# A change to a kernel

A Trainium2 kernel in raw Bass. Each change is traced through the code before it is run; then its result is given, and at the end why.

## The inputs

From the reference program:

~~~python
D_MODEL = 1024
BATCH = 1
SEQ = 512
DEPTH = 1
DEC_BATCH = 8
DEC_SEQ = 16
PAST_LEN = 1024
CHUNK = 64
GLA_BLOCK = 16
EPS = 1e-6
SSD_HEADS = 16
SSD_HEAD_DIM = 64
SSD_INNER = SSD_HEADS * SSD_HEAD_DIM
SSD_GROUPS = 2
SSD_STATE = 128
SSD_CONV = 4
SSD_CONV_DIM = SSD_INNER + 2 * SSD_GROUPS * SSD_STATE
GLA_HEADS = 4
GLA_DK = 128
GLA_DV = 256
GLA_RANK = 16
GLA_TAU = 16.0
ML_HEADS = 4
ML_DK = 256
ML_DV = 256
ML_INNER = ML_HEADS * ML_DV
FFN_HIDDEN = -(-8 * D_MODEL // (3 * 256)) * 256
IN_SPLITS = (SSD_INNER, SSD_CONV_DIM, SSD_HEADS,
             GLA_HEADS * GLA_DK, GLA_HEADS * GLA_DK, GLA_HEADS * GLA_DV,
             GLA_HEADS * GLA_DV, GLA_RANK,
             ML_HEADS * ML_DK, ML_HEADS * ML_DK, ML_INNER,
             ML_HEADS, ML_HEADS, ML_INNER,
             3 * D_MODEL)
IN_DIM = sum(IN_SPLITS)
kernel_name = 'gated_parallel_ssd_gla_mlstm_stream_step'
~~~

The reference program's inputs, by name, type and shape:

~~~text
x_prompt: float32 [1, 512, 1024]
x_sample: float32 [8, 16, 1024]
c_prompt: float32 [1, 1024]
c_sample: float32 [8, 1024]
state_ssd_conv: float32 [1, 8, 3, 1536]
state_ssd: float32 [1, 8, 16, 64, 128]
state_gla: float32 [1, 8, 4, 128, 256]
state_mlstm_c: float32 [1, 8, 4, 256, 256]
state_mlstm_n: float32 [1, 8, 4, 256]
state_mlstm_m: float32 [1, 8, 4]
w_ada: float32 [1, 1024, 6144]
b_ada: float32 [1, 6144]
g_pre_mix: float32 [1, 1024]
g_post_mix: float32 [1, 1024]
g_pre_ffn: float32 [1, 1024]
g_post_ffn: float32 [1, 1024]
w_in: float32 [1, 1024, 12840]
ssd_conv_w: float32 [1, 4, 1536]
ssd_conv_b: float32 [1, 1536]
ssd_dt_bias: float32 [1, 16]
ssd_a_log: float32 [1, 16]
ssd_d: float32 [1, 16]
ssd_norm: float32 [1, 1024]
gla_w_gate: float32 [1, 16, 512]
gla_b_gate: float32 [1, 512]
gla_norm: float32 [1, 1024]
ml_b_i: float32 [1, 4]
ml_b_f: float32 [1, 4]
ml_b_o: float32 [1, 1024]
ml_norm: float32 [1, 1024]
b_branch: float32 [1, 3072]
w_br_ssd: float32 [1, 1024, 1024]
w_br_gla: float32 [1, 1024, 1024]
w_br_ml: float32 [1, 1024, 1024]
w_out: float32 [1, 1024, 1024]
w_ffn_gate: float32 [1, 1024, 2816]
w_ffn_up: float32 [1, 1024, 2816]
w_ffn_down: float32 [1, 2816, 1024]
~~~

## The kernel

This version passes the check below. Parts that the changes do not touch are left out, as marked.

~~~python
from contextlib import ExitStack
import numpy as np
import concourse.bass as bass
from concourse import mybir
F32 = mybir.dt.float32
F32R = mybir.dt.float32r
ALU = mybir.AluOpType
ACT = mybir.ActivationFunctionType
AX = mybir.AxisListType.X
P = 128
D = 1024
KT = D // P
SEQ, DEC_B, DEC_S = 512, 8, 16
T = SEQ + DEC_B * DEC_S
# ... lines 15 to 17 left out
NSTREAM = 1 + DEC_B
# ... lines 19 to 23 left out
FF = 2816
EPS = 1e-6
NEG = -1e30
CB = 512
C_Z, C_XBC, C_DT = 0, 1024, 2560
# ... lines 29 to 95 left out
def adaln(nc, consts, c_all, w_ada, b_ada, mod):
    NCH = 6 * D // CB
    with ExitStack() as stack:
# ... lines 99 to 101 left out
        c_t = m.sb("c_t", [P, KT, NSTREAM])
        w = m.sb("w", [P, 3, KT, CB])
        bias = m.sb("bias", [NSTREAM, 6 * D])
        rows = m.sb("rows", [NSTREAM, 6 * D])
        ct_ps = m.ps("ct_ps", [P, KT, NSTREAM])
        acc = m.ps("acc", [P, 2, CB])
# ... lines 108 to 112 left out
        w_k = w_ada[0].rearrange("(k p) n -> p k n", p=P)
        with nc.Block() as block:
            @block.sync
            def _(sp):
# ... lines 117 to 119 left out
                for s in range(3):
                    sp.dma_start(w[:, s], w_k[:, :, s * CB:(s + 1) * CB]).then_inc(w_in[s], 16)
                with sp.Fori(0, NCH // 3 - 1) as i:
                    for s in range(3):
                        col = sp.snap(i * (3 * CB) + (3 + s) * CB)
                        sp.wait_ge(w_used, i * 3 + s + 1)
                        sp.dma_start(w[:, s], w_k[:, :, bass.ds(col, CB)]).then_inc(w_in[s], 16)
                sp.wait_ge(row_done, NCH + 2)
                sp.dma_start(mod, rows[:]).then_inc(stored, 16)
# ... lines 129 to 134 left out
            def _(pe):
                pe.wait_ge(silu_done, 1)
                for k in range(KT):
# ... lines 138 to 141 left out
                with pe.Fori(0, NCH // 6) as i:
                    for j in range(6):
# ... lines 144 to 146 left out
                        for k in range(KT):
                            last = nc.tensor.matmul(acc[0:NSTREAM, j % 2, :], c_t[:, k, :], w[:, s, k, :],
                                                    start=(k == 0), stop=(k == KT - 1))
                        last.then_inc(w_used, 1)
            @block.vector
            def _(dve):
# ... lines 153 to 156 left out
                with dve.Fori(0, NCH // 2) as i:
                    for j in range(2):
                        dve.wait_ge(w_used, i * 2 + j + 1)
                        at = bass.ds(i * (2 * CB) + j * CB, CB)
                        nc.vector.tensor_tensor(rows[:, at], acc[0:NSTREAM, j, :], bias[:, at],
                                                ALU.add).then_inc(row_done, 1)
def load_modulation(sp, dst, mod, part, sem, sample):
    src = mod[:, part * D:(part + 1) * D]
# ... lines 165 to 170 left out
def split_tile(nc, m, consts, act_hi, act_lo):
    tr = m.ps("tr", [P, 2, 4, P])
    tr_done, tr_hi, tr_lo = m.sem("tr_done"), m.sem("tr_hi"), m.sem("tr_lo")
    ident = consts("ident")
    def at(t, q):
        return slice(None), slice(4 * q, 4 * q + 4), slice(t * P, (t + 1) * P)
    def transpose(pe, n, rows):
        for q in range(2):
            pe.wait_ge(tr_lo, n * 2 + q + 1)
            for k in range(4):
                last = nc.tensor.transpose(tr[:, q, k, :], rows[:, (4 * q + k) * P:(4 * q + k + 1) * P], ident)
            last.then_inc(tr_done, 1)
    def hi(act, n, t):
        for q in range(2):
            act.wait_ge(tr_done, n * 2 + q + 1)
            nc.scalar.activation(act_hi[at(t, q)], tr[:, q], ACT.Copy).then_inc(tr_hi, 1)
    def lo(dve, n, t):
        for q in range(2):
            dve.wait_ge(tr_hi, n * 2 + q + 1)
# ... lines 190 to 196 stand in the diff
        squares = m.sb("squares", [P, D])
        stat = m.sb("stat", [P, 2, NT, 4])
        loaded = [m.sem("loaded0"), m.sem("loaded1")]
        stored = [m.sem("stored0"), m.sem("stored1")]
        mod_in = m.sem("mod_in")
        sum_done, mean_done, root_done = m.sem("sum_done"), m.sem("mean_done"), m.sem("root_done")
        x_free, y_done, h_done = m.sem("x_free"), m.sem("y_done"), m.sem("h_done")
        n_mod = 0
        if post is not None:
            gate_part, g_post, residual, dst = post
            res, y = m.sb("res", [P, 2, D]), m.sb("y", [P, 2, D])
            gate, gp = m.sb("gate", [P, 2, D]), m.sb("gp", [P, D])
            n_mod += 16 * (2 + DEC_B)
        if pre is not None:
            shift_part, scale_part, g_pre = pre
            h = m.sb("h", [P, 2, D])
            mods, gq = m.sb("mods", [P, 2, 2, D]), m.sb("gq", [P, D])
            transpose, hi, lo, tr_lo = split_tile(nc, m, consts, act_hi, act_lo)
            n_mod += 16 * (1 + 2 * (1 + DEC_B))
        steps = (post is not None) + (pre is not None)
        per_tile = 32 if post is not None else 16
        with nc.Block() as block:
            @block.sync
            def _(sp):
                def load(t):
                    if t >= 2:
                        sp.wait_ge(x_free, t - 1)
                    sp.dma_start(x[:, t % 2, :], source(t)).then_inc(loaded[t % 2], 16)
                    if post is not None:
                        sp.dma_start(res[:, t % 2, :], residual(t)).then_inc(loaded[t % 2], 16)
                load(0)
                if post is not None:
                    sp.dma_start(gp[:], rows_of(g_post, P)).then_inc(mod_in, 16)
                    for v in range(2):
                        load_modulation(sp, gate[:, v, :], mod, gate_part, mod_in, v == 1)
                if pre is not None:
                    sp.dma_start(gq[:], rows_of(g_pre, P)).then_inc(mod_in, 16)
                    for v in range(2):
                        for k, part in enumerate((shift_part, scale_part)):
                            load_modulation(sp, mods[:, v, k, :], mod, part, mod_in, v == 1)
                load(1)
                if st is not None:
                    st.load(sp, 0, 0, first)
                for t in range(NT):
                    if t + 2 < NT:
                        load(t + 2)
# ... lines 243 to 248 stand in the diff
            @block.scalar
            def _(act):
                def stats(n, k, src, t):
                    nc.scalar.activation(squares[:], src, ACT.Square, accum_out=stat[:, k, t, 0:1]
                                         ).then_inc(sum_done, 1)
                    act.wait_ge(mean_done, n + 1)
                    nc.scalar.activation(stat[:, k, t, 2:3], stat[:, k, t, 1:2], ACT.Sqrt).then_inc(root_done, 1)
                for t in range(NT):
                    act.wait_ge(loaded[t % 2], per_tile * (t // 2 + 1))
                    stats(steps * t, 0, x[:, t % 2, :], t)
                    if steps == 2:
                        act.wait_ge(y_done, t + 1)
# ... lines 261 to 270 stand in the diff
                    dve.drain().then_inc(tr_lo, 2)
                if st is not None:
                    dve.drain().then_inc(st.lo_done, 1)
                dve.wait_ge(mod_in, n_mod)
                for v in range(2):
                    if post is not None:
                        nc.vector.tensor_tensor(gate[:, v, :], gate[:, v, :], gp[:], ALU.mult)
                    if pre is not None:
                        nc.vector.scalar_tensor_tensor(mods[:, v, 1, :], mods[:, v, 1, :], 1.0, gq[:], ALU.add,
                                                       ALU.mult)
                dve.drain()
                def apply(n, k, dst, src, factor, addend, t, read=None):
                    dve.wait_ge(sum_done, n + 1)
                    nc.vector.tensor_scalar(stat[:, k, t, 1:2], stat[:, k, t, 0:1], 1.0 / D, EPS, ALU.mult,
                                            ALU.add).then_inc(mean_done, 1)
                    dve.wait_ge(root_done, n + 1)
                    nc.vector.reciprocal(stat[:, k, t, 3:4], stat[:, k, t, 2:3])
                    dve.drain()
                    nc.vector.scalar_tensor_tensor(dst, src, stat[:, k, t, 3:4], factor, ALU.mult, ALU.mult)
                    dve.drain()
                    return nc.vector.tensor_tensor(dst, dst, addend, ALU.add)
                for t in range(NT):
                    v, s = (0 if t < NPT else 1), t % 2
                    if post is not None:
                        if t >= 2:
                            dve.wait_ge(stored[s], 16 * (t // 2))
                        apply(steps * t, 0, y[:, s, :], x[:, s, :], gate[:, v, :], res[:, s, :], t
                              ).then_inc(y_done, 1)
                        dve.wait_ge(y_done, t + 1)
                        dve.drain().then_inc(x_free, 1)
                    if pre is not None:
                        if t >= 2:
                            dve.wait_ge(tr_lo, 2 * t)
                        n, k = (2 * t + 1, 1) if post is not None else (t, 0)
                        src = y[:, s, :] if post is not None else x[:, s, :]
                        apply(n, k, h[:, s, :], src, mods[:, v, 1, :], mods[:, v, 0, :], t).then_inc(h_done, 1)
                        if post is None:
# ... lines 308 to 317 stand in the diff
                    for t in range(NT):
                        pe.wait_ge(h_done, t + 1)
                        transpose(pe, t, h[:, t % 2, :])
class Stream:
    def __init__(self, nc, stack, tag, act_hi, act_lo):
        self.nc, self.act_hi, self.act_lo = nc, act_hi, act_lo
        m = self.m = Ctx(nc, stack, tag)
        self.extra = {}
        self.raw = m.sb("raw", [P, KT, CB])
        self.hi = m.sb("hi", [P, 2, KT, CB], F32R)
        self.lo = m.sb("lo", [P, 2, KT, CB], F32R)
        self.acc = m.ps("acc", [P, 2, CB])
        self.loaded, self.hi_done = m.sem("loaded"), m.sem("hi_done")
        self.lo_done = m.sem("lo_done")
        self.used = m.sem("used")
        self.acc_full = m.sem("acc_full")
        self.acc_read = m.sem("acc_read")
    def load(self, sp, n, s, pieces):
        if not (isinstance(n, int) and n == 0):
            sp.wait_ge(self.lo_done, snapped(sp, n + 1))
        for dst, src in pieces:
            sp.dma_start(dst, src).then_inc(self.loaded, 16)
    def split_hi(self, act, n, s, kt=KT):
        act.wait_ge(self.loaded, n * 32 + 32 + (self.extra.get(n, 0) if isinstance(n, int) else 0))
# ... lines 342 to 351 stand in the diff
        nc = self.nc
        ahi, alo = act or (self.act_hi, self.act_lo)
        n = len(kts)
        tok = slice(t * P, (t + 1) * P)
        for j, k in enumerate(kts):
            wl, wh = self.lo[:, s, k0 + k, c0:c0 + cols], self.hi[:, s, k0 + k, c0:c0 + cols]
            out = self.acc[:, u % 2, 0:cols]
            nc.tensor.matmul(out, ahi[:, k, tok], wl, start=(j == 0), stop=False)
            nc.tensor.matmul(out, alo[:, k, tok], wh, start=False, stop=False)
            last = nc.tensor.matmul(out, ahi[:, k, tok], wh, start=False, stop=(j == n - 1))
        last.then_inc(self.acc_full, 1)
    def unit_cm(self, pe, u, s, j, half):
        nc = self.nc
        tok = slice(half * HALF, (half + 1) * HALF)
        col = slice(j * P, (j + 1) * P)
        out = self.acc[:, u % 2, 0:HALF]
        for k in range(KT):
            nc.tensor.matmul(out, self.lo[:, s, k, col], self.act_hi[:, k, tok], start=(k == 0), stop=False)
            nc.tensor.matmul(out, self.hi[:, s, k, col], self.act_lo[:, k, tok], start=False, stop=False)
            last = nc.tensor.matmul(out, self.hi[:, s, k, col], self.act_hi[:, k, tok], start=False,
                                    stop=(k == KT - 1))
        last.then_inc(self.acc_full, 1)
def snapped(eng, value):
    return value if isinstance(value, int) else eng.snap(value)
def w_halves(st, w_k, col):
    h = KT // 2
    return [(st.raw[:, q * h:(q + 1) * h, :], w_k[:, q * h:(q + 1) * h, bass.ds(col, CB)]) for q in range(2)]
def paired(eng, n0, count, peel=0):
# ... lines 380 to 382 left out
    if pairs:
        with eng.Fori(0, pairs) as i:
# ... lines 385 to 388 left out
def in_projections(nc, st, w_in, bias_sources, pt, pm):
    segs = [("CM", "copy", C_XBC, R_XBC, 3), ("CM", "copy", C_GQ, R_GQ, 2), ("CM", "copy", C_MQ, R_MQ, 4),
            ("TM", "silu", C_Z, S_Z, 2), ("TM", "copy", C_GV, S_GV, 2), ("TM", "silu", C_GR, S_GR, 2),
            ("TM", "copy", C_MV, S_MV, 2), ("TM", "gate", C_MO, S_MO, 8)]
    w_k = w_in[0].rearrange("(k p) n -> p k n", p=P)
    NS = 5
    with ExitStack() as stack:
        m = Ctx(nc, stack, "ip_")
        tm_out = m.sb("tm_out", [P, NS, CB])
# ... lines 398 to 400 left out
        st.extra[sum(seg[4] for seg in segs)] = 16
        tm_stored = [m.sem("tm_stored%d" % s) for s in range(NS)]
        cm_stored = [m.sem("cm_stored%d" % s) for s in range(4)]
        def walk(eng, body):
            n0 = u0 = 0
            tm = cm = 0
            for seg in segs:
                kind, how, col, dst, count = seg
                per = 8 if kind == "CM" else 5
                for off, s in paired(eng, n0, count, peel=1 if seg is segs[-1] else 0):
                    body(seg, n0 + off, off, s, off * per + u0, off + (cm if kind == "CM" else tm),
                         (u0 + per * ((s - n0) % 2)) % 2)
                n0 += count
                u0 += per * count
                if kind == "CM":
                    cm += count
                else:
                    tm += count
            return n0, u0, tm, cm
        with nc.Block() as block:
            @block.sync
            def _(sp):
# ... lines 423 to 429 stand in the diff
                st.load(sp, n, n % 2, [(st.raw[:, :, d:d + w], w_k[:, :, c:c + w])
                                       for d, c, w in ((0, C_DT, 16), (16, C_GLR, 16), (32, C_MI, 8))])
            @block.scalar
            def _(act):
                for s in tm_stored + cm_stored:
                    act.drain().then_inc(s, 16)
                def body(seg, n, off, s, u, r, bank0):
                    kind, how, _, dst, _ = seg
                    st.split_hi(act, n + 1, 1 - s)
                    if kind == "CM":
                        for j in range(8):
                            row = snapped(act, off * CB + (dst + (j // 2) * P))
                            act.wait_ge(st.acc_full, u + j + 1)
                            act.wait_ge(cm_stored[j % 4], (r * 2 + j // 4) * 16 + 16)
                            nc.scalar.activation(cm_out[:, j % 4, :], st.acc[:, (bank0 + j) % 2, 0:HALF],
                                                 ACT.Copy).then_inc(st.acc_read, 1)
                            act.wait_ge(st.acc_read, u + j + 3)
                            act.dma_start(pt[bass.ds(row, P), (j % 2) * HALF:(j % 2 + 1) * HALF],
                                          cm_out[:, j % 4, :]).then_inc(cm_stored[j % 4], 16)
                        return
                    c = snapped(act, off * CB + dst)
                    for t in range(NT):
# ... lines 452 to 462 left out
                        act.dma_start(pm[t * P:(t + 1) * P, bass.ds(c, CB)], tm_out[:, t, :]
# ... lines 464 to 478 left out
            def _(dve):
                dve.wait_ge(bias_in, 32)
                def body(seg, n, off, s, u, r, bank0):
                    st.split_lo(dve, n + 1, 1 - s)
                    if seg[1] == "gate":
                        at = bass.ds(snapped(dve, off * CB), CB)
# ... lines 485 to 508 left out
def convolution(nc, consts, pt, conv_w, conv_b, history, cvt, xtm, out_prompt, out_sample):
# ... lines 510 to 512 left out
    with ExitStack() as stack:
# ... lines 514 to 535 left out
        with nc.Block() as block:
            @block.sync
            def _(sp):
# ... lines 539 to 541 left out
                with sp.Fori(0, NC // 2) as i:
# ... lines 543 to 555 left out
            def _(dve):
# ... lines 557 to 562 left out
                with dve.Fori(0, NC // 2) as i:
# ... lines 564 to 590 left out
            def _(act):
# ... lines 592 to 596 left out
                with act.Fori(0, NC // 2) as i:
# ... lines 598 to 614 left out
            def _(pe):
# ... lines 616 to 621 left out
                with pe.Fori(0, NC // 2) as i:
# ... lines 623 to 631 left out
def tiles(eng, tile):
    with eng.Fori(0, NPT) as i:
        tile(i, i + 1, False)
    tile(NPT, NPT + 1, True)
def stream_pairs(eng, body):
    with eng.Fori(0, DEC_B // 2) as i:
        for s in range(2):
            body(i, s)
def ssd(nc, consts, cvt, xtm, pm, dt_bias, a_log, d_skip, norm, state_in, state_prompt, state_sample, y_out):
    H, N, G = SSD_H, SSD_N, 2
    HG = H // G
    with ExitStack() as stack:
# ... lines 644 to 674 left out
        with nc.Block() as block:
            @block.sync
            def _(sp):
# ... lines 678 to 680 left out
                def tile(i, v, smp):
                    t0 = snapped(sp, i * P)
                    t0p = bass.ds(t0, P)
                    v, stores = snapped(sp, v), snapped(sp, i * 16 + 16)
# ... lines 685 to 689 left out
                    if smp:
                        for s in range(2):
                            sp.dma_start(s_in[:, s], state_rows[s]).then_inc(E("s_in%d" % s), 16)
                        with sp.Fori(0, DEC_B // 2 - 1) as j:
# ... lines 694 to 759 left out
            def _(dve):
# ... lines 761 to 764 left out
                def tile(i, v, smp):
# ... lines 766 to 780 left out
                    nc.vector.tensor_tensor(sm[:, TA, :], ps_a[:, H:2 * H], sm[:, AC, :], ALU.subtract
                                            ).then_inc(E("tail"), 1)
                    for g in range(G):
                        dve.wait_ge(E("dexp"), i * 4 + 2 * g + 2)
                        dve.wait_ge(E("scores"), v)
                        part = w[:, g * HG:(g + 1) * HG, :]
                        nc.vector.tensor_tensor(part, part, over(ps_s[:, g * P:(g + 1) * P], 1, HG), ALU.mult
# ... lines 788 to 819 left out
                    for g in range(G):
                        nc.vector.tensor_tensor(y[:, g * 512:(g + 1) * 512].rearrange("p (h q) -> p h q", h=HG),
                                                ps_i[:, g, :].rearrange("p (h q) -> p h q", h=HG),
                                                over(sm[:, EA, g * HG:(g + 1) * HG], 2, SSD_P), ALU.mult)
# ... lines 824 to 852 left out
            def _(pe):
# ... lines 854 to 856 left out
                def tile(i, v, smp):
# ... lines 858 to 879 left out
                    for g in range(G):
                        pe.wait_ge(E("w"), i * 2 + g + 1)
                        for h in range(g * HG, (g + 1) * HG):
                            nc.tensor.matmul(ps_y[:, g, (h % HG) * SSD_P:(h % HG + 1) * SSD_P], w[:, h, :],
# ... lines 884 to 931 left out
def gla(nc, consts, pt, pm, w_gate, b_gate, norm, state_in, state_prompt, state_sample, y_out):
# ... lines 933 to 937 left out
    with ExitStack() as stack:
# ... lines 939 to 951 left out
        qg, kt = m.sb("qg", [P, H, P]), m.sb("kt", [P, H, P])
# ... lines 953 to 974 left out
        with nc.Block() as block:
            @block.sync
            def _(sp):
                sp.dma_start(nrm[:], rows_of(norm, P)).then_inc(E("par_in"), 16)
                sp.dma_start(gb[:], rows_of(b_gate, P)).then_inc(E("par_in"), 16)
                sp.dma_start(gw[:], w_gate).then_inc(E("par_in"), 16)
                def tile(i, vv, smp):
                    tok = bass.ds(snapped(sp, i * P), P)
                    vv = snapped(sp, vv)
# ... lines 984 to 988 left out
                    if smp:
# ... lines 990 to 992 left out
                        with sp.Fori(0, DEC_B // 2 - 1) as j:
# ... lines 994 to 1048 left out
            def _(dve):
# ... lines 1050 to 1053 left out
                def tile(i, vv, smp):
# ... lines 1055 to 1063 left out
                    nc.vector.scalar_tensor_tensor(la[:], la[:], 0.0, la_abs[:], ALU.min, ALU.subtract)
# ... lines 1065 to 1070 left out
                    def arg(j):
                        if j < n_l:
# ... lines 1073 to 1075 left out
                            nc.vector.tensor_tensor(e[:, :, 0, :], r, b[:, :, 0, :], ALU.subtract)
                            nc.vector.tensor_tensor(e[:, :, 1, :], b[:, :, 1, :], r, ALU.subtract)
                        elif j == n_l:
                            nc.vector.tensor_copy(ex[:, j % 2], bc[:])
                        else:
                            end, w = ends(smp)
                            e = flat(ex[:, j % 2]).rearrange("p (n w) -> p n w", w=w)
                            nc.vector.tensor_tensor(e, end, flat(bc[:]).rearrange("p (n w) -> p n w", w=w),
                                                    ALU.subtract)
                        dve.drain().then_inc(E("arg"), 1)
                    def factor(j):
# ... lines 1087 to 1098 left out
                        else:
                            nc.vector.tensor_tensor(kt[:], ex[:, j % 2], qk[:, 1], ALU.mult
                                                    ).then_inc(E("kt"), 1)
# ... lines 1102 to 1161 left out
            def _(pe):
# ... lines 1163 to 1165 left out
                def tile(i, vv, smp):
# ... lines 1167 to 1192 left out
                    pe.wait_ge(E("kt"), vv)
                    for h in range(H):
                        last = nc.tensor.transpose(ps_a[:, h * P:(h + 1) * P], kt[:, h, :], ident)
# ... lines 1196 to 1231 left out
def mlstm(nc, consts, pt, pm, b_i, b_f, norm, c_in, n_in, m_in, out_prompt, out_sample, y_out):
    H, V, K = ML_H, ML_V, ML_K
    V1 = V + 1
    U, G, F, MT, MI, WI, EM, WT, DC, DEN, REC = range(11)
    with ExitStack() as stack:
# ... lines 1237 to 1272 left out
        with nc.Block() as block:
            @block.sync
            def _(sp):
# ... lines 1276 to 1280 left out
                def tile(i, vv, smp):
                    tok = bass.ds(snapped(sp, i * P), P)
                    vv = snapped(sp, vv)
# ... lines 1284 to 1289 left out
                    if smp:
                        c_half(sp, 0)
                        with sp.Fori(0, DEC_B - 1) as j:
# ... lines 1293 to 1304 left out
            def _(act):
                act.drain().then_inc(E("y_out"), 16)
                act.drain().then_inc(E("c_out"), 16)
                def tile(i, vv, smp):
# ... lines 1309 to 1327 left out
                    if smp:
# ... lines 1329 to 1345 left out
                        with act.Fori(0, DEC_B) as b:
# ... lines 1347 to 1370 left out
            def _(dve):
# ... lines 1372 to 1376 left out
                def tile(i, vv, smp):
# ... lines 1378 to 1382 left out
                    nc.vector.scalar_tensor_tensor(gt[:, H:2 * H], gt[:, H:2 * H], 0.0, gt2[:, 2, :], ALU.min,
                                                   ALU.subtract).then_inc(E("lf"), 1)
# ... lines 1385 to 1388 left out
                    nc.vector.tensor_tensor(sm[:, U, :], gt[:, 0:H], fm[:, 0, :], ALU.subtract
# ... lines 1390 to 1396 left out
                    nc.vector.tensor_tensor(sm[:, WI, :], sm[:, MI, :], sm[:, G, :], ALU.subtract)
# ... lines 1398 to 1402 left out
                    nc.vector.tensor_tensor(gt2[:, 2, :], gt2[:, 0, :], gt2[:, 1, :], ALU.subtract)
# ... lines 1404 to 1417 left out
                    if smp:
# ... lines 1419 to 1434 left out
                        with dve.Fori(0, DEC_B) as b:
# ... lines 1436 to 1493 left out
            def _(pe):
                pe.drain().then_inc(E("inter"), 1)
                pe.wait_ge(E("par_in"), 80)
                def tile(i, vv, smp):
# ... lines 1498 to 1585 left out
                    with pe.Fori(0, DEC_B) as b:
# ... lines 1587 to 1616 left out
def merge_branches(nc, consts, st, act_hi, act_lo, ys, weights, gates, sink):
    NB = 3
    g_t = gates.rearrange("(t p) n -> p t n", p=P)
    with ExitStack() as stack:
        m = Ctx(nc, stack, "mb_")
        y = m.sb("y", [P, 2, D])
        gate = m.sb("gate", [P, 2, NT, CB])
        merged = m.sb("merged", [P, NT, D])
        product = m.sb("product", [P, 2, CB])
        out = m.sb("out", [P, 2, CB])
        transpose, hi, lo, tr_lo = split_tile(nc, m, consts, act_hi, act_lo)
# ... lines 1628 to 1632 left out
        with nc.Block() as block:
            @block.sync
            def _(sp):
# ... lines 1636 to 1639 left out
                def load_w(i, c):
                    st.load(sp, i * 2 + c, c, w_halves(st, weights[i].rearrange("(k p) n -> p k n", p=P), c * CB))
                def load_gate(i, c):
                    if i > 0:
                        sp.wait_ge(merge_done, i * 2 * NT + (c - 1) * NT)
                    col = i * D + c * CB
                    sp.dma_start(gate[:, c], g_t[:, :, col:col + CB]).then_inc(gate_in[c], 16)
# ... lines 1647 to 1666 left out
            def _(act):
                for s in stored:
                    act.drain().then_inc(s, 16)
                st.split_hi(act, 0, 0)
                for t in range(NT - 1):
                    hi(act, t, t)
                def product_steps(i):
                    st.split_hi(act, i * 2 + 1, 1)
                    hi(act, i * NT + NT - 1, NT - 1)
                    st.split_hi(act, i * 2 + 2, 0)
                    for t in range(NT - 1):
                        hi(act, i * NT + NT + t, t)
                with act.Fori(0, NB) as i:
                    product_steps(i)
                st.split_hi(act, 2 * NB + 1, 1)
                hi(act, NB * NT + NT - 1, NT - 1)
                for c in range(2):
                    for t in range(NT):
# ... lines 1685 to 1691 left out
                        act.dma_start(sink(t)[:, c * CB:(c + 1) * CB], out[:, n % 2, :]).then_inc(stored[n % 2], 16)
# ... lines 1693 to 1695 left out
            def _(dve):
                dve.drain().then_inc(tr_lo, 2)
                dve.drain().then_inc(st.lo_done, 1)
                nc.vector.memset(merged[:], 0.0)
                st.split_lo(dve, 0, 0)
                for t in range(NT - 1):
                    lo(dve, t, t)
                def merge(i, c, t):
# ... lines 1704 to 1708 left out
                    part = merged[:, t, c * CB:(c + 1) * CB]
# ... lines 1710 to 1713 left out
                with dve.Fori(0, NB) as i:
                    merge(i, 0, 0)
                    st.split_lo(dve, i * 2 + 1, 1)
                    merge(i, 0, 1)
                    lo(dve, i * NT + NT - 1, NT - 1)
# ... lines 1719 to 1721 left out
                    st.split_lo(dve, i * 2 + 2, 0)
                    for t in range(1, NT):
                        merge(i, 1, t)
                        lo(dve, i * NT + NT + t - 1, t - 1)
                st.split_lo(dve, 2 * NB + 1, 1)
                lo(dve, NB * NT + NT - 1, NT - 1)
            @block.tensor
            def _(pe):
# ... lines 1730 to 1752 left out
                with pe.Fori(0, NB - 1) as i:
# ... lines 1754 to 1759 left out
HG = 256
def gu_pieces(st, w_gate, w_up, c):
    return [(st.raw[:, :, j * HG:(j + 1) * HG], w.rearrange("(k p) n -> p k n", p=P)[:, :, bass.ds(c, HG)])
            for j, w in enumerate((w_gate, w_up))]
def ffn(nc, st, w_gate, w_up, w_down, act_hi, act_lo, sink):
    NG = FF // HG
    with ExitStack() as stack:
        m = Ctx(nc, stack, "ff_")
        total = m.sb("total", [P, NT, D])
        sg = m.sb("sg", [P, 2, HALF])
        f = m.sb("f", [P, 2, HALF])
        f_hi = m.sb("f_hi", [P, 2, 2, T], F32R)
        f_lo = m.sb("f_lo", [P, 2, 2, T], F32R)
        ps_g, ps_u = m.ps("ps_g", [P, 2, CB]), m.ps("ps_u", [P, 2, CB])
        gu_full, silu_done, f_done = m.sem("gu_full"), m.sem("silu_done"), m.sem("f_done")
        fh_done, fl_done = m.sem("fh_done"), m.sem("fl_done")
        dn_full, dn_read, stored = m.sem("dn_full"), m.sem("dn_read"), m.sem("stored")
        def steps(eng, gu, dn):
            gu(0, 0, 0, 0)
            with eng.Fori(0, (NG - 1) // 2) as r:
                gu(r * 4 + 1, 1, r * 2 + 1, 1)
                dn(r * 4 + 2, 0, r * 2, 0)
                gu(r * 4 + 3, 1, r * 2 + 2, 0)
                dn(r * 4 + 4, 0, r * 2 + 1, 1)
            dn(2 * NG - 1, 1, NG - 1, 0)
        def down(ap, s):
            return ap[:, s, 0:4].rearrange("p (k c) n -> p k (c n)", k=2)
        with nc.Block() as block:
# ... lines 1788 to 1794 stand in the diff
                    dst = st.raw[:, 0:4].rearrange("p (k c) n -> p k (c n)", k=2)
                    st.load(sp, n, s, [(dst[:, k, :], w_down[bass.ds(c, P), :]) for k, c in ((0, c0), (1, c1))])
                steps(sp, gu, dn)
                sp.wait_ge(dn_read, 10 * NG + 2)
                for t in range(NT):
                    sp.dma_start(sink(t), total[:, t, :]).then_inc(stored, 16)
                sp.wait_ge(stored, 16 * NT)
            @block.scalar
            def _(act):
                def gu(n, s, i, b):
                    st.split_hi(act, n + 1, 1 - s, 4 if s == 1 else KT)
                    for q in range(4):
                        act.wait_ge(gu_full, i * 8 + 2 * q + 1)
                        act.wait_ge(fl_done, i * 4 + q + 1)
                        nc.scalar.activation(sg[:, q % 2, :], ps_g[:, q % 2, 0:HALF], ACT.Silu
                                             ).then_inc(silu_done, 1)
                        act.wait_ge(f_done, i * 4 + q + 1)
                        act.wait_ge(dn_full, i * 10 - 9 if not isinstance(i, int) else 1)
                        nc.scalar.activation(f_hi[:, b, q // 2, (q % 2) * HALF:(q % 2 + 1) * HALF],
                                             f[:, q % 2, :], ACT.Copy).then_inc(fh_done, 1)
                def dn(n, s, i, b):
                    if not isinstance(n, int):
                        st.split_hi(act, n + 1, 1 - s)
                steps(act, gu, dn)
            @block.vector
            def _(dve):
                dve.drain().then_inc(fl_done, 2)
                nc.vector.memset(total[:], 0.0)
                def gu(n, s, i, b):
                    st.split_lo(dve, n + 1, 1 - s, 4 if s == 1 else KT)
                    for q in range(4):
                        dve.wait_ge(silu_done, i * 4 + q + 1)
                        dve.wait_ge(gu_full, i * 8 + 2 * q + 2)
                        nc.vector.tensor_tensor(f[:, q % 2, :], ps_u[:, q % 2, 0:HALF], sg[:, q % 2, :], ALU.mult
                                                ).then_inc(f_done, 1)
                        dve.wait_ge(fh_done, i * 4 + q + 1)
                        at = (slice(None), b, q // 2, slice((q % 2) * HALF, (q % 2 + 1) * HALF))
# ... lines 1832 to 1840 stand in the diff
                steps(dve, gu, dn)
            @block.tensor
            def _(pe):
                pe.drain().then_inc(st.used, 2)
                pe.drain().then_inc(dn_read, 2)
                pe.drain().then_inc(dn_full, 1)
                def gu(n, s, i, b):
                    st.split_ready(pe, n)
                    for q in range(4):
                        tok = slice((q % 2) * HALF, (q % 2 + 1) * HALF)
                        pe.wait_ge(fl_done, i * 4 + q + 1)
                        for ps, c in ((ps_g, 0), (ps_u, HG)):
                            col = slice(c + (q // 2) * P, c + (q // 2 + 1) * P)
                            out = ps[:, q % 2, 0:HALF]
                            for k in range(KT):
                                nc.tensor.matmul(out, st.lo[:, s, k, col], act_hi[:, k, tok], start=(k == 0),
                                                 stop=False)
                                nc.tensor.matmul(out, st.hi[:, s, k, col], act_lo[:, k, tok], start=False,
                                                 stop=False)
                                last = nc.tensor.matmul(out, st.hi[:, s, k, col], act_hi[:, k, tok], start=False,
                                                        stop=(k == KT - 1))
                            last.then_inc(gu_full, 1)
                    pe.drain().then_inc(st.used, 1)
                def dn(n, s, i, b):
                    st.split_ready(pe, n)
                    pe.wait_ge(fl_done, i * 4 + 4 + 2)
                    hi, lo = down(st.hi, s), down(st.lo, s)
                    for j in range(10):
                        pe.wait_ge(dn_read, i * 10 + j + 1)
                        tok = slice((j // 2) * P, (j // 2 + 1) * P)
                        col = slice((j % 2) * CB, (j % 2 + 1) * CB)
                        out = st.acc[:, j % 2, :]
                        for k in range(2):
                            nc.tensor.matmul(out, f_hi[:, b, k, tok], lo[:, k, col], start=(k == 0), stop=False)
                            nc.tensor.matmul(out, f_lo[:, b, k, tok], hi[:, k, col], start=False, stop=False)
                            last = nc.tensor.matmul(out, f_hi[:, b, k, tok], hi[:, k, col], start=False,
                                                    stop=(k == 1))
                        last.then_inc(dn_full, 1)
                    pe.drain().then_inc(st.used, 1)
                steps(pe, gu, dn)
def build(nc, a, outs):
    with ExitStack() as stack:
        g = Ctx(nc, stack, "")
        scratch = lambda name, shape: nc.dram_tensor(name, shape, F32, kind="Internal").ap()
        mod = scratch("mod", [NSTREAM, 6 * D])
        rows_a, rows_b = scratch("rows_a", [T, D]), scratch("rows_b", [T, D])
        pt, pm = scratch("pt", [R_ALL, T]), scratch("pm", [T, S_ALL])
        table = g.sb("table", [P, CONST_ALL])
        act_hi, act_lo = g.sb("act_hi", [P, KT, T], F32R), g.sb("act_lo", [P, KT, T], F32R)
        def consts(name):
            at, w = CONST_AT[name]
            return table[:, at:at + w]
        table_in = g.sem("table_in")
        with nc.Block() as block:
            @block.sync
            def _(sp):
                sp.dma_start(table[:], a["table"]).then_inc(table_in, 16)
                sp.wait_ge(table_in, 16)
        def x_rows(t):
            return a["x_prompt"][0, t * P:(t + 1) * P, :] if t < NPT else \
                a["x_sample"].rearrange("b s d -> (b s) d")
        adaln(nc, consts, (a["c_prompt"], a["c_sample"]), a["w_ada"], a["b_ada"], mod)
        row = lambda ap: lambda t: ap[t * P:(t + 1) * P, :]
        with ExitStack() as products:
# ... lines 1905 to 1910 stand in the diff
        convolution(nc, consts, pt, a["ssd_conv_w"][0], a["ssd_conv_b"], a["state_ssd_conv"][0], cvt, xtm,
                    outs[2][0, 0], outs[8][0])
        ys = scratch("ys", [3, T, D])
        ssd(nc, consts, cvt, xtm, pm, a["ssd_dt_bias"][0], a["ssd_a_log"][0], a["ssd_d"][0], a["ssd_norm"][0],
            a["state_ssd"][0], outs[3][0, 0], outs[9][0], ys[0])
        gla(nc, consts, pt, pm, a["gla_w_gate"][0], a["gla_b_gate"][0], a["gla_norm"][0], a["state_gla"][0],
            outs[4][0, 0], outs[10][0], ys[1])
        mlstm(nc, consts, pt, pm, a["ml_b_i"][0], a["ml_b_f"][0], a["ml_norm"][0], a["state_mlstm_c"][0],
              a["state_mlstm_n"][0], a["state_mlstm_m"][0], [o[0, 0] for o in outs[5:8]],
              [o[0] for o in outs[11:14]], ys[2])
        with ExitStack() as products:
            st = Stream(nc, products, "mg_", act_hi, act_lo)
            merge_branches(nc, consts, st, act_hi, act_lo, ys, [a[w][0] for w in ("w_br_ssd", "w_br_gla", "w_br_ml", "w_out")],
                           pm[:, S_BR:S_SMALL], row(rows_a))
        x1 = scratch("x1", [T, D])
# ... lines 1926 to 1932 stand in the diff
            return outs[0][0, t * P:(t + 1) * P, :] if t < NPT else outs[1].rearrange("b s d -> (b s) d")
        norm_block(nc, consts, "n4_", mod, None, None, row(rows_b), post=(5, a["g_post_ffn"][0], row(x1), y_rows))
_INS = ["x_prompt", "x_sample", "c_prompt", "c_sample", "state_ssd_conv", "state_ssd", "state_gla",
        "state_mlstm_c", "state_mlstm_n", "state_mlstm_m", "w_ada", "b_ada", "g_pre_mix", "g_post_mix",
        "g_pre_ffn", "g_post_ffn", "w_in", "ssd_conv_w", "ssd_conv_b", "ssd_dt_bias", "ssd_a_log", "ssd_d",
        "ssd_norm", "gla_w_gate", "gla_b_gate", "gla_norm", "ml_b_i", "ml_b_f", "ml_b_o", "ml_norm",
        "b_branch", "w_br_ssd", "w_br_gla", "w_br_ml", "w_out", "w_ffn_gate", "w_ffn_up", "w_ffn_down"]
_STATES = [(HIST, XBC), (SSD_H, SSD_P, SSD_N), (GLA_H, GLA_K, GLA_V), (ML_H, ML_V, ML_K), (ML_H, ML_K), (ML_H,)]
_OUTS = [(1, SEQ, D), (DEC_B, DEC_S, D)] + [(1, 1) + s for s in _STATES] + [(1, DEC_B) + s for s in _STATES]
def kernel(**inputs):
    import concourse.bacc as bacc
    from concourse.bass_utils import run_bass_kernel_spmd
    nc = bacc.Bacc("TRN2", target_bir_lowering=False, num_devices=1)
    arrays, args = {}, {}
    for name in _INS:
        arrays["in_" + name] = np.ascontiguousarray(inputs[name])
        args[name] = nc.dram_tensor("in_" + name, arrays["in_" + name].shape, F32, kind="ExternalInput").ap()
    arrays["in_table"] = constant_table()
# ... lines 1951 to 1955 left out
~~~

## The check

Each version is built for the chip and then run in the instruction-level simulator with its race detector on. The run must end, and the outputs must be finite and agree with the reference within bounds. A version can fail by a data race, a semaphore race, a deadlock, NaN or inf, wrong values, a read of memory that it has not written, or a refusal by the build. The simulator fills memory that was never written with NaN and refuses most reads of bytes that still belong to an earlier tile.

## Change 1, to the kernel above

~~~diff
--- before.py
+++ after.py
@@ -190,7 +190,8 @@
             nc.vector.tensor_tensor(act_lo[at(t, q)], tr[:, q], act_hi[at(t, q)].bitcast(F32), ALU.subtract
                                     ).then_inc(tr_lo, 1)
     return transpose, hi, lo, tr_lo
-def norm_block(nc, consts, tag, mod, act_hi, act_lo, source, st=None, first=None, post=None, pre=None):
+def norm_block(nc, consts, tag, mod, act_hi, act_lo, source, st=None, first=None, second=None, post=None,
+               pre=None):
     with ExitStack() as stack:
         m = Ctx(nc, stack, tag)
         x = m.sb("x", [P, 2, D])
@@ -243,6 +244,8 @@
                     if post is not None:
                         sp.wait_ge(y_done, t + 1)
                         sp.dma_start(dst(t), y[:, t % 2, :]).then_inc(stored[t % 2], 16)
+                if st is not None:
+                    st.load(sp, 1, 1, second)
                 if post is not None:
                     for s in range(2):
                         sp.wait_ge(stored[s], 16 * ((NT + 1 - s) // 2))
@@ -261,10 +264,10 @@
                         stats(2 * t + 1, 1, y[:, t % 2, :], t)
                     if pre is not None and t >= 1:
                         hi(act, t - 1, t - 1)
+                    if st is not None and t == 2:
+                        st.split_hi(act, 0, 0)
                 if pre is not None:
                     hi(act, NT - 1, NT - 1)
-                if st is not None:
-                    st.split_hi(act, 0, 0)
             @block.vector
             def _(dve):
                 if pre is not None:
@@ -308,10 +311,10 @@
                             dve.drain().then_inc(x_free, 1)
                         if t >= 1:
                             lo(dve, t - 1, t - 1)
+                    if st is not None and t == 3:
+                        st.split_lo(dve, 0, 0)
                 if pre is not None:
                     lo(dve, NT - 1, NT - 1)
-                if st is not None:
-                    st.split_lo(dve, 0, 0)
             if pre is not None:
                 @block.tensor
                 def _(pe):
@@ -342,10 +345,12 @@
         if not (isinstance(n, int) and n == 0):
             act.wait_ge(self.used, n + 1)
         self.nc.scalar.activation(self.hi[:, s, 0:kt], self.raw[:, 0:kt], ACT.Copy).then_inc(self.hi_done, 1)
-    def split_lo(self, dve, n, s, kt=KT):
+    def split_lo(self, dve, n, s, kt=KT, k0=0, last=True):
         dve.wait_ge(self.hi_done, n + 1)
-        self.nc.vector.tensor_tensor(self.lo[:, s, 0:kt], self.raw[:, 0:kt],
-                                     self.hi[:, s, 0:kt].bitcast(F32), ALU.subtract).then_inc(self.lo_done, 1)
+        ins = self.nc.vector.tensor_tensor(self.lo[:, s, k0:kt], self.raw[:, k0:kt],
+                                           self.hi[:, s, k0:kt].bitcast(F32), ALU.subtract)
+        if last:
+            ins.then_inc(self.lo_done, 1)
     def split_ready(self, pe, n):
         pe.wait_ge(self.lo_done, n + 2)
     def unit_tm(self, pe, u, s, t, cols=CB, kts=range(KT), act=None, k0=0, c0=0):
@@ -423,7 +428,7 @@
                 sp.dma_start(bias[:, 0:D], rows_of(bias_sources[0], P)).then_inc(bias_in, 16)
                 sp.dma_start(bias[:, D:4 * D], rows_of(bias_sources[1], P)).then_inc(bias_in, 16)
                 def load(seg, n, off, s, *_):
-                    if not (isinstance(n, int) and n == 0):
+                    if not (isinstance(n, int) and n <= 1):
                         col = snapped(sp, off * CB + seg[2])
                         st.load(sp, n, s, w_halves(st, w_k, col))
                 n, *_ = walk(sp, load)
@@ -1788,7 +1793,7 @@
             @block.sync
             def _(sp):
                 def gu(n, s, i, b):
-                    if not (isinstance(n, int) and n == 0):
+                    if not isinstance(n, int):
                         st.load(sp, n, s, gu_pieces(st, w_gate, w_up, snapped(sp, i * HG)))
                 def dn(n, s, i, b):
                     c0, c1 = snapped(sp, i * HG), snapped(sp, i * HG + P)
@@ -1832,9 +1837,11 @@
                         nc.vector.tensor_tensor(f_lo[at], f[:, q % 2, :], f_hi[at].bitcast(F32), ALU.subtract
                                                 ).then_inc(fl_done, 1)
                 def dn(n, s, i, b):
-                    if not isinstance(n, int):
-                        st.split_lo(dve, n + 1, 1 - s)
                     for j in range(10):
+                        if not isinstance(n, int) and j in (3, 6):
+                            h = KT // 2
+                            st.split_lo(dve, n + 1, 1 - s, kt=h if j == 3 else KT, k0=0 if j == 3 else h,
+                                        last=(j == 6))
                         dve.wait_ge(dn_full, i * 10 + j + 2)
                         part = total[:, j // 2, (j % 2) * CB:(j % 2 + 1) * CB]
                         nc.vector.tensor_tensor(part, part, st.acc[:, j % 2, :], ALU.add).then_inc(dn_read, 1)
@@ -1905,6 +1912,7 @@
             st = Stream(nc, products, "in_", act_hi, act_lo)
             w_k = a["w_in"][0].rearrange("(k p) n -> p k n", p=P)
             norm_block(nc, consts, "n1_", mod, act_hi, act_lo, x_rows, st, w_halves(st, w_k, C_XBC),
+                       w_halves(st, w_k, C_XBC + CB),
                        pre=(0, 1, a["g_pre_mix"][0]))
             in_projections(nc, st, a["w_in"], (a["ml_b_o"][0], a["b_branch"][0]), pt, pm)
         cvt, xtm = scratch("cvt", [XBC, T]), scratch("xtm", [T, XBC])
@@ -1926,7 +1934,7 @@
         with ExitStack() as products:
             st = Stream(nc, products, "fs_", act_hi, act_lo)
             norm_block(nc, consts, "n2_", mod, act_hi, act_lo, row(rows_a), st,
-                       gu_pieces(st, a["w_ffn_gate"][0], a["w_ffn_up"][0], 0),
+                       *(gu_pieces(st, a["w_ffn_gate"][0], a["w_ffn_up"][0], c) for c in (0, HG)),
                        post=(2, a["g_post_mix"][0], x_rows, row(x1)), pre=(3, 4, a["g_pre_ffn"][0]))
             ffn(nc, st, a["w_ffn_gate"][0], a["w_ffn_up"][0], a["w_ffn_down"][0], act_hi, act_lo, row(rows_b))
         def y_rows(t):
~~~

### Trace

1. The hunks, in order.
- `norm_block` signature: adds `second=None`.
- SP in `norm_block`: after the tile loop, `st.load(sp, 1, 1, second)` touches `st.raw`, `loaded` and `lo_done`.
- Scalar in `norm_block`: `split_hi(act, 0, 0)` moves from the end to `t == 2` (`raw`, `hi[:,0]`, `hi_done`).
- Vector in `norm_block`: `split_lo(dve, 0, 0)` moves to `t == 3` (`lo[:,0]`, `lo_done`).
- `Stream.split_lo`: gains `k0` and `last`; only the last part increments `lo_done`.
- `in_projections` SP: skips the load for an integer `n <= 1` instead of `n == 0`.
- `ffn` SP `gu`: skips the load for every integer `n`.
- `ffn` Vector `dn`: the split moves into the `j` loop, halves at `j == 3` and `j == 6`.
- `build`: two calls pass a second block of pieces (columns `C_XBC + CB`, and `HG`).

2. Signature and operands. `w_halves` gives two pieces, and so does `gu_pieces`; each load therefore raises `loaded` by 32. In the `n2_` call the starred generator fills `first` and `second` after `st`. The `n4_` call leaves `st` as None, so the new conditions skip. No tile grows.

3. The load of 1 in `norm_block`. Here `n` is 1, so `sp.wait_ge(self.lo_done, n + 1)` waits for 2. The Vector engine gives 1 by `dve.drain().then_inc(st.lo_done, 1)`, and `split_lo(0)` gives the second. Does SP block anything that the Vector engine needs at `t == 3`? With NT = 5 the tile loads up to 4 are issued inside the SP loop, ahead of this wait, so the wait can be met. `split_lo(0)` itself waits for `hi_done >= 1`, so both readers of `raw` are finished before the new write. This load in isolation is ordered.

4. The moved splits. Scalar at `t == 2` waits for `loaded >= 32`, the first load issued before the SP loop. Vector at `t == 3` waits for `hi_done >= 1`, which Scalar gives at the end of its trip 2. Scalar's trip 2 needs Vector's statistics for trip 2 and the transposes of tile 1, all ahead of Vector's `t == 3`. No cycle results.

5. The half splits in `dn`. For `dn(r*4 + 2, 0, ...)` the calls are `kt=4, k0=0, last=False` at `j == 3`, and `kt=8, k0=4, last=True` at `j == 6`; they cover k 0..3 and 4..7 of slot 1. `lo_done` rises once, so the count per step stands. Can it stall? Before the split, PE's `j` loop waits only for `dn_read` for its own `j`. Scalar's `split_hi(n + 1)` needs `used >= n + 2`, and with 2 added at the start that is step `n - 1` finished. No wait points back to `j >= 3`. The early half is covered by a later increment on the same Vector queue, which the Trainium skill calls strict FIFO. No failure is established here.

6. The `in_projections` skip. Block 1 must not be loaded again, and that holds only if `walk` hands over `n = 1` as a Python integer. The peeling lines of `paired` (380 to 382, 385 to 388) are left out, so this cannot be settled. If 1 comes from inside the `Fori`, block 1 is loaded twice there as well.

7. The `ffn` skip. The printed `steps` is unchanged: `gu(0, 0, 0, 0)`, then `with eng.Fori(0, (NG - 1) // 2) as r:` with `gu(r * 4 + 1, 1, r * 2 + 1, 1)`. NG = 2816 / 256 = 11, so there are 5 trips. The only integer `n` that reaches `gu` is 0. Is `r * 4 + 1` an integer at r = 0? The loop variable is a runtime value: `dn` uses the same test, `if not isinstance(n, int)`, to tell loop calls from the final `dn(2 * NG - 1, ...)`. The new test therefore skips exactly what the old one skipped.

8. The first trip is followed with numbers. At r = 0, `gu` has n = 1 and i = 1, and calls `st.load(sp, 1, 1, gu_pieces(..., HG))`. That is the same block that `norm_block` `n2_` already loaded. The wait `lo_done >= 2` has been met since `split_lo(0)`, so two further DMAs into all of `raw` are issued at once. `loaded` was 32 after block 0, reaches 64 with the early load, and heads for 96 with the repeat.

9. Does anything order the repeat against the early load? SP in `norm_block` afterwards waits only for `stored`, never for `loaded >= 64`. The Trainium skill (DMA: Bandwidth & Descriptors) says that DMAs on one queue are not ordered in completion and that only the completion semaphore gives the order. Both DMA pairs write `raw`, a write after a write with no wait on completion between them.

10. Does anything order it against the reader? Scalar in `gu(0, 0, 0, 0)` calls `st.split_hi(act, 1, 1, KT)`, which waits for `loaded >= 64` and `used >= 2`. PE gives the two `used` increments at once with its drain. The 64 can come from the early load alone, so `ACT.Copy` reads `raw[:, 0:8]` while the repeat still writes it. Vector's `split_lo(1)` reads the same bytes, ordered only after Scalar. Nothing from the repeat's completion leads to either read. This is a data race on `raw`, present even though the bytes written are equal.

11. The same counts also touch the semaphore. `loaded >= 64` can be filled by one early piece and one repeated piece, so different increments can meet the wait.

12. A later step: `split_hi(2)` waits for 96. The repeat supplies that 96 without block 2. The load of block 2 waits only for `lo_done >= 3`, so Scalar can take `raw` with block 1 in it, or half overwritten. Every later step stays 32 ahead of its data, so values go wrong as well if the run continues.

13. Weighing. The duplicate load at the start of `ffn` is certain, since it rests on printed lines. Its first consequence is the unordered write of `raw` against the early load and against the reads of `split_hi(1)`. The ambiguous `loaded` wait arises from the same cause and ranks next; wrong values come later. If `paired` keeps n = 1 inside a loop, the same race appears earlier, in `in_projections`. The forecast is a failure by a data race on `st.raw`.

Verdict before the run: it fails with a data race (chance of passing: 4 in 100).

### Result

The version failed with a data race.

~~~text
RaceCondition: Single-core race (core 0)
WRITE(fs_raw) without proper synchronization with prior op READ(fs_raw) which is Activation instruction #933, but this WRITE is only synchronized with Activation instructions through #932. The current op is SDMA packets on HWDGE queue of SP (qSPDynamicHW) engines 0,1,2,3,4,5,6,7,8,9,10,11,12,13,14,15 (#347 on engine 0).
Prior Instruction I-9805 : ACT Activation wait:S[fs_used]>=2 out=[dt.float32r@fs_hi_set+4096:[[8192, 128], [1, 4096]]] in=[dt.float32@fs_raw_set:[[4096, 128], [1, 4096]], 0, 1, 0] func=ActivationFunctionType.Copy  update:S[fs_hi_done]++1
Current Instruction I-9744 :  SP DMACopy out=[dt.float32@fs_raw_set:[[4096, 128], [512, 8], [1, 256]], R64[SP_bcreg0_lo:SP_bcreg0_hi]] in=[dt.float32@in_w_ffn_gate_set:R[SP_tmp_9742][[2816, 128], [360448, 8], [1, 256]], R64[SP_bcreg0_lo:SP_bcreg0_hi]] queue=qSPDynamicHW mode=Copy oob_is_err=True cce_op=AluOpType.bypass single_packet=False ant_dge_precooked=True  update:S[fs_loaded]+=16
~~~

## Trying a fix

Step 10 found this fault: Activation #933, waiting on `fs_used`>=2 and writing `fs_hi`+4096, is `split_hi(1)`; the unordered WRITE(`fs_raw`) is the repeat's `in_w_ffn_gate` half. `gu` must recognise block 1 on SP, so only SP's first trip is peeled; other engines test integers differently.

~~~diff
--- before.py
+++ after.py
@@ -1780,11 +1780,15 @@
         fh_done, fl_done = m.sem("fh_done"), m.sem("fl_done")
         dn_full, dn_read, stored = m.sem("dn_full"), m.sem("dn_read"), m.sem("stored")
-        def steps(eng, gu, dn):
+        def steps(eng, gu, dn, peel=0):
             gu(0, 0, 0, 0)
-            with eng.Fori(0, (NG - 1) // 2) as r:
+            def trip(r):
                 gu(r * 4 + 1, 1, r * 2 + 1, 1)
                 dn(r * 4 + 2, 0, r * 2, 0)
                 gu(r * 4 + 3, 1, r * 2 + 2, 0)
                 dn(r * 4 + 4, 0, r * 2 + 1, 1)
+            for r in range(peel):
+                trip(r)
+            with eng.Fori(0, (NG - 1) // 2 - peel) as r:
+                trip(r + peel)
             dn(2 * NG - 1, 1, NG - 1, 0)
         def down(ap, s):
@@ -1794,5 +1798,5 @@
             def _(sp):
                 def gu(n, s, i, b):
-                    if not isinstance(n, int):
+                    if not (isinstance(n, int) and n <= 1):
                         st.load(sp, n, s, gu_pieces(st, w_gate, w_up, snapped(sp, i * HG)))
                 def dn(n, s, i, b):
@@ -1800,5 +1804,5 @@
                     dst = st.raw[:, 0:4].rearrange("p (k c) n -> p k (c n)", k=2)
                     st.load(sp, n, s, [(dst[:, k, :], w_down[bass.ds(c, P), :]) for k, c in ((0, c0), (1, c1))])
-                steps(sp, gu, dn)
+                steps(sp, gu, dn, peel=1)
                 sp.wait_ge(dn_read, 10 * NG + 2)
                 for t in range(NT):
~~~

SP now skips blocks 0 and 1, issues 2, 3 and 4 with integer arguments, then runs four trips for 5 to 20 and the final 21. Each block raises `loaded` by 32 exactly once, so `split_hi(n)` waits for its own data. The other engines keep five trips and their integer tests. Remaining risks are arithmetic on `r + peel` and a fault in the half splits that the race hid; both look small. Chance of passing: 88 in 100.

The patched version passed the check.

The pass confirms that the repeated load was the fault and that nothing else fails the check behind it; the patched version was not run on a chip. The patch cures the fault: SP loads each block once, and block 1 stays early. It adds no wait and gives up no part of the change. The half splits at `j` 3 and 6 passed along with the rest, so no run proves them alone.

## Why change 1 failed

The rule, from the message and the code: a DMA's write and another engine's read of the same bytes must be ordered by a wait, whichever of them is to come first. Before the change block 1 was loaded only once, in the loop, so `split_hi(1)` could not pass its count of 64 until that load had landed, and the next load waited for `split_lo(1)`.

A chip would be exposed too (not run): the repeat rewrites equal bytes, but `loaded` then runs 32 ahead, so `split_hi(2)` can pass its 96 before block 2 has landed.

The trace in hindsight. The trace's forecast was right. Steps 8 and 10 decided it, and both hold: the repeat at r = 0, and the read that the early load alone can release. The message shows that pair, with the read coming first.

Step 6 rested on the left-out lines of `paired`. The patched version keeps `n <= 1` in `in_projections` and passes, which settles that doubt in the simulator.

Step 5 relied on FIFO order for the early half. The Trainium skill (VectorE: DVE Perf Modes) warns that the DRAIN after an instruction does not make its data visible to the next one. That was measured on consecutive Vector instructions; here the three adds for `j` 3, 4 and 5 stand between the two halves, and the reader is the PE, released by the second half's increment. The warning therefore does not make step 5 false, and the pass of the retained split settles nothing about a chip.

Step 9's write against write is not what the message reports, nor are the surplus counts of steps 11 and 12. The patched version has none of the three, since block 1 is loaded once.

To carry over. When a load is moved ahead into an earlier block, check that the old loop no longer issues it, including where its index is a runtime value that an `isinstance(n, int)` test cannot catch, and recount the load semaphore against each later wait.
